# A trunk block: four sequence mixers, output projection and cross-attention

A Trainium2 kernel in Tile, and a series of changes to it. Each change is traced through the code, then its result is given.

The kernel normalises 1024 rows of 1024 columns, transposes them on the PE and keeps the operands of its projections as a high and a low F32R part, so that `mm3` forms a product from three matmuls. Projections feed several mixers, among them a chunked recurrence with 16 chunks (`cprep`, `cgram`, `cchain`, `cpost`) and an mLSTM (`mpre`, `mlstm`); results pass through DRAM scratch such as `yu`, `avd` and `zT`. Projection generators wait in `fillers`, and `fill(n)` advances them between the steps of a mixer so that their matmuls occupy the gaps. Inside `tc.manual_schedule(engines={PE})` the PE keeps the order in which the code issues its work, while the other engines may be reordered. Tracked tile accesses give the semaphores, and a tile's slot in a pool is freed once all its accessors are done.

## The inputs

The reference program's inputs, by name, type and shape:

~~~text
x: float32 [1, 1024, 1024]
mem: float32 [1, 256, 1024]
pre_norm_g: float32 [1, 1024]
post_norm_g: float32 [1, 1024]
w_in: float32 [1, 1024, 3724]
b_in: float32 [1, 3724]
conv_a: float32 [1, 4, 512]
norm_a_g: float32 [1, 256]
pool_w: float32 [1, 4, 64, 64]
pool_scale: float32 [1, 256]
shift_mu_c: float32 [1, 896]
decay_w0: float32 [1, 256]
decay_w2: float32 [1, 64, 256]
iclr_a0: float32 [1, 256]
iclr_a2: float32 [1, 64, 256]
key_k: float32 [1, 256]
key_a: float32 [1, 256]
bonus_u: float32 [1, 256]
gn_c_g: float32 [1, 256]
gn_c_b: float32 [1, 256]
qk_norm_d: float32 [1, 2, 64]
w_out: float32 [1, 1024, 1024]
mem_norm_g: float32 [1024]
xattn_pre_g: float32 [1, 1024]
xattn_post_g: float32 [1, 1024]
xattn_wq: float32 [1, 1024, 1024]
xattn_wkv: float32 [1, 1024, 2048]
xattn_wo: float32 [1, 1024, 1024]
~~~

## The kernel

This version passes the check below. Parts that the changes do not touch are left out, as marked.

~~~python
import math
from contextlib import ExitStack
import concourse.bass as bass
import concourse.tile as tile
from concourse import mybir
from concourse._compat import with_exitstack
F32 = mybir.dt.float32
F32R = mybir.dt.float32r
AF = mybir.ActivationFunctionType
ALU = mybir.AluOpType
AX = mybir.AxisListType
PSUM = bass.MemoryType.PSUM
DRAM = bass.MemoryType.DRAM
PE = mybir.EngineType.PE
S = 1024
D = 1024
NT = S // 128
EPS = 1e-6
GN_EPS = 64e-5
CDEC = 0.5 * math.exp(-0.5)
NEG = -1e30
O_AQ, O_AK, O_AV, O_AG, O_AZ = 0, 256, 512, 768, 776
O_BX, O_BZ = 1032, 1288
O_CR, O_CK, O_CV, O_CW, O_CZ = 1544, 1800, 2056, 2312, 2440
O_DQ, O_DK, O_DV, O_DF, O_DZ = 2696, 2952, 3208, 3464, 3468
def bcast(ap, n):
    return bass.AP(tensor=ap.tensor, offset=ap.offset, ap=[[0, 128], [1, n]])
@with_exitstack
def tile_trunk(ctx: ExitStack, tc: tile.TileContext, a, out, dbg=None):
    nc = tc.nc
    V, G, SC, T, SY = nc.vector, nc.gpsimd, nc.scalar, nc.tensor, nc.sync
    dbg = dbg or {}
    def dump(name, ap):
        if name in dbg:
            SY.dma_start(dbg[name], ap)
    cnt = [0]
    def nm(p):
        cnt[0] += 1
        return f"{p}_{cnt[0]}"
    class Pool:
        def __init__(self, name, tags, side="left", space=None):
            kw = {"side": side} if space is None else {"space": space}
            self.g = tc.tile_pool(name=name, bufs=1, reuse_waits="tile", **kw)
            self.p = self.g.__enter__()
            self.tags = tags
        def __call__(self, tag, shape, dt=F32):
            return self.p.tile(shape, dt, tag=tag, bufs=self.tags[tag], name=nm(tag))
        def one(self, name, shape, dt=F32):
            return self.p.tile(shape, dt, tag=name, bufs=1, name=name)
        def close(self):
            self.g.__exit__(None, None, None)
# ... lines 52 to 57 left out
    dp = ctx.enter_context(tc.tile_pool(name="dp", bufs=1, space=DRAM))
    def psum(**tags):
        cur["ps"] = {t_: Pool(nm("ps" + t_), {t_: n}, space=PSUM) for t_, n in tags.items()}
    def psum_close():
        for p_ in reversed(list(cur["ps"].values())):
            p_.close()
    def ps(tag, shape):
        return cur["ps"][tag](tag, shape)
    def f32(ap):
        return ap.bitcast(F32)
    def v3(t):
        return t.rearrange("p (a b) -> p a b", a=8)
    def h4(ap):
        return ap.rearrange("p (h v) -> p h v", h=4)
    def bc4(ap):
        return ap[:, :, None].to_broadcast([128, 4, 64])
    wcount = {"wr": 0, "wh": 0, "wl": 0}
    def wtile(kind, shape):
        dt = F32 if kind == "wr" else F32R
        n = wcount[kind]
        wcount[kind] += 1
        if cur["wp0"] is not None:
            a1, a0 = cur["wp"].tags[kind], cur["wp0"].tags[kind]
            if n % (a1 + a0) >= a1:
                return cur["wp0"](kind, shape, dt)
        return cur["wp"](kind, shape, dt)
# ... lines 84 to 100 left out
    def wpiece(wd, c0, n, kk, scale=None):
        v = wd.rearrange("(k p) c -> p k c", p=128)
        for q in range(0, 8, kk):
            hi, lo = wload(v[:, q:q + kk, c0:c0 + n], scale and scale[q:q + kk])
            for x in range(kk):
                yield q + x, hi[:, x, :], lo[:, x, :]
    def mm3(o, lh, ll, rh, rl, st, sp, skip=False):
        T.matmul(o, lh, rh, start=st, stop=False, skip_group_check=skip)
        T.matmul(o, lh, rl, start=False, stop=False, skip_group_check=skip)
        T.matmul(o, ll, rh, start=False, stop=sp, skip_group_check=skip)
    def rstd_pow(tag, ss, n, eps, w=1):
        r = base(tag, [128, w])
        G.tensor_scalar(r, ss, 1.0 / n, eps, op0=ALU.mult, op1=ALU.add)
        G.tensor_tensor(r, r, mhalf[:, 0:w], op=ALU.pow)
        return r
    def norm_rows(src, gbc, dst):
        r = base("tn", [128, 1])
        SC.activation(dst, src, AF.Square, accum_out=r)
        r = rstd_pow("tn", r, D, EPS)
        V.scalar_tensor_tensor(dst, src, r, gbc, op0=ALU.mult, op1=ALU.mult)
    def gload(pool, tag, ap):
        g = pool(tag, [128, 1024])
        SY.dma_start(g, bcast(ap, 1024))
        return g
    def split_evac(hi, lo, p, scale=None):
        if scale is None:
            SC.copy(hi, p)
            V.tensor_tensor(lo, p, f32(hi), op=ALU.subtract)
        else:
            SC.activation(hi, p, AF.Copy, scale=scale)
            V.scalar_tensor_tensor(lo, p, scale, f32(hi), op0=ALU.mult, op1=ALU.subtract)
    kTd = dp.tile([1024, 256], F32, name="kTd")
    dN = dp.tile([128, 32, 32], F32, name="dN")
    dTt = dp.tile([128, 32, 32], F32, name="dTt")
    dTn = dp.tile([128, 32, 32], F32, name="dTn")
    vwd = dp.tile([1024, 1024], F32, name="vwd")
    zT = dp.tile([1024, 1024], F32, name="zT")
    rT = dp.tile([1024, 1024], F32, name="rT")
    x1d = dp.tile([1024, 1024], F32, name="x1d")
    ybT = dp.tile([256, 1024], F32, name="ybT")
    yu = dp.tile([1024, 2, 256], F32, name="yu")
    avd = dp.tile([1024, 256], F32, name="avd")
    dvd = dp.tile([1024, 256], F32, name="dvd")
# ... lines 144 to 186 left out
    RS = m0.one("RS", [128, 2, 256])
# ... lines 188 to 192 left out
    def hslice(k, t0, n):
        q, t1 = 2 * (t0 // 512) + k // 4, t0 % 512
        return hTh[q][:, k % 4, t1:t1 + n], hTl[q][:, k % 4, t1:t1 + n]
    def xnorm(i):
        x_t = xp("x", [128, 1024])
        SY.dma_start(x_t, a["x"][0, i * 128:(i + 1) * 128, :])
        xn = xp("xn", [128, 1024])
        norm_rows(x_t, pg, xn)
        return xn
    def xtile(i, xn):
        ts = slice(i % 4 * 128, (i % 4 + 1) * 128)
        for q in range(2):
            p = ps("tr", [128, 4, 128])
            for k in range(4):
                T.transpose(p[:, k, :], xn[:, (4 * q + k) * 128:(4 * q + k + 1) * 128], ident)
            w = 2 * (i // 4) + q
            split_evac(hTh[w][:, :, ts], hTl[w][:, :, ts], p)
# ... lines 210 to 255 left out
    V.tensor_tensor(pd[:, 11:18], pc[:, 29:36], pc[:, 6:13], op=ALU.mult)
    def col(i):
        return pc[:, i:i + 1]
    invc = c2.one("invc", [128, 2, 17])
# ... lines 260 to 268 left out
    def vwprep(h):
        return [[wload(a["xattn_wo"][0, h * 256 + j * 128:h * 256 + (j + 1) * 128, q * 512:(q + 1) * 512]) for q in range(2)]
                for j in range(2)]
# ... lines 272 to 298 left out
    EE = [[pl(t_, [128, 2, 8, 2, 64]) for pl, t_ in ((eh, "t"), (cm, "ee"))] for _ in range(2)]
# ... lines 300 to 322 left out
    split_evac(lora[0], lora[1], raw)
    def run(g):
        for _ in g:
            pass
    fillers, after = [], []
    def defer(n, f):
        after.append([n, f])
    def fill(n):
        while n > 0 and fillers:
            try:
                w = next(fillers[0]) or 1
            except StopIteration:
                fillers.pop(0)
                continue
            n -= w
            for d in after:
                d[0] -= w
            for d in [d for d in after if d[0] <= 0]:
                after.remove(d)
                d[1]()
# ... lines 343 to 357 left out
    def ngemm_i(wd, c0, n, act, evac):
        w = list(wpiece(wd, c0, n, 2))
        for i in range(NT):
            p = ps("mm", [128, 512])
            for k, wh, wl in w:
                mm3(p[:, 0:n], *act(i, k), wh, wl, k == 0, k == 7)
            evac(i, p[:, 0:n])
    def ngemm_q(wd, c0, n, act, evac):
        w = []
        for i0, ni in ((0, 2), (2, 2), (4, 4)):
            p = [ps("mm", [128, 512]) for _ in range(ni)]
            for k, wh, wl in (wpiece(wd, c0, n, 2) if i0 == 0 else w):
                if i0 == 0:
                    w.append((k, wh, wl))
                for i in range(ni):
                    mm3(p[i][:, 0:n], *act(i0 + i, k), wh, wl, k == 0, k == 7)
# ... lines 374 to 377 left out
    def ngemm_h(wd, c0, act, evac, nt=4):
        w = []
        for t0 in range(0, NT, nt):
            p = [ps("mm", [128, 2, 256]) for _ in range(nt // 2)]
            for k, wh, wl in (w or wpiece(wd, c0, 256, 2)):
                if t0 == 0 and nt < NT:
                    w = w + [(k, wh, wl)]
                for i in range(nt):
                    mm3(p[i // 2][:, i % 2, :], *act(t0 + i, k), wh, wl, k == 0 and i % 2 == 0, k == 7, True)
                    yield
            for i in range(nt):
                evac(t0 + i, p[i // 2][:, i % 2, :])
    def hact(i, k):
        return hslice(k, i * 128, 128)
    shifted, act = [None] * 7, {}
    vpad = [None] * 2
    def cproj(i0, nt):
        def ev(c, p):
            i = i0 + c
            if 4 <= i < 6:
                r = cm("v", [128, 1152])
                G.memset(r[:, 0:64], 0.0)
                G.memset(r[:, 1088:1152], 0.0)
                vpad[i - 4] = r
                r = r[:, 64:1088]
            else:
                r = c1("rk", [128, 1024])
            for hf in range(2):
                act["cproj"] = SC.activation(r[:, hf * 512:(hf + 1) * 512], p[hf], AF.Identity, bias=col(6 + i), scale=pd[:, i:i + 1])
            V.tensor_tensor(r[:, 0:1], r[:, 0:1], pd[:, 11 + i:12 + i], op=ALU.subtract)
            V.scalar_tensor_tensor(r[:, 1:513], p[0], col(29 + i), r[:, 1:513], op0=ALU.mult, op1=ALU.add)
            V.scalar_tensor_tensor(r[:, 513:1024], p[1][:, 0:511], col(29 + i), r[:, 513:1024], op0=ALU.mult, op1=ALU.add)
            shifted[i] = r
        yield from tgemm(O_CR + i0 * 128, nt, ev)
    BK = [[None, None], [None, None]]
    EG = [None, None]
    BON = [None, None]
    PH = (slice(0, 64), slice(64, 128))
    KN, cwa = {}, []
    def cnorm(hf, j):
        ck, hs = shifted[2 + j], slice(hf * 512, (hf + 1) * 512)
        kk = c1("sq", [128, 512])
        SC.activation(kk, ck[:, hs], AF.Square, scale=col(40 + j))
        hi, lo = c1("sp", [128, 512], F32R), c1("sp", [128, 512], F32R)
        split_evac(hi, lo, kk)
        yield
        p = ps("sm", [128, 512])
        T.matmul(p, onesr, hi, start=True, stop=False)
        T.matmul(p, onesr, lo, start=False, stop=True)
        V.tensor_scalar(kk, p, 1e-24, None, op0=ALU.max)
        SC.activation(kk, kk, AF.Ln)
        act["cnorm"] = SC.activation(kk, kk, AF.Exp, scale=-0.5)
        V.scalar_tensor_tensor(kk, ck[:, hs], col(40 + j), kk, op0=ALU.mult, op1=ALU.mult)
        KN[hf, j] = kk
    def csplit(hf):
        cwa[:] = [c1("sp", [128, 512], F32R) for _ in range(2)]
        split_evac(cwa[0], cwa[1], shifted[6][:, hf * 512:(hf + 1) * 512])
    def cprep(hf, j):
        hs, js = slice(hf * 512, (hf + 1) * 512), slice(j * 128, (j + 1) * 128)
        cr, ck = shifted[j], shifted[2 + j]
        if j == 0:
            BON[hf] = cm("bon", [128, 4, 4])
            EG[hf] = cm("eg", [128, 2, 8])
        bk = cm("bk", [128, 8, 2, 64])
        BK[j][hf] = bk
        ep = c1("ep", [128, 8, 65])
        p = ps("sm", [128, 512])
        mm3(p, lora[0][0:64, js], lora[1][0:64, js], cwa[0][0:64], cwa[1][0:64], True, True)
        gc = c1("gc", [128, 512])
        SC.activation(gc, p, AF.Tanh, bias=col(36 + j), scale=0.5)
        p = ps("sm", [128, 512])
        mm3(p, lora[0][64:128, js], lora[1][64:128, js], cwa[0][64:128], cwa[1][64:128], True, True)
        ta = c1("ta", [128, 512])
        SC.activation(ta, p, AF.Tanh, bias=col(38 + j), scale=0.5)
        if hf == 0 and j == 1:
            csplit(1)
        V.tensor_scalar(gc, gc, 1.0, None, op0=ALU.add)
        V.tensor_tensor_scan(gc, smask.rearrange("p a b -> p (a b)"), gc, 0.0, op0=ALU.mult, op1=ALU.add)
        G.memset(ep[:, :, 0:1], 1.0)
        SC.activation(ep[:, :, 1:65], v3(gc), AF.Exp, scale=-CDEC)
        V.tensor_copy(EG[hf][:, j, :], ep[:, :, 64])
        act["cprep"] = SC.activation(gc, gc, AF.Exp, scale=CDEC)
        kk = KN.pop((hf, j))
        km = c1("km", [128, 512])
        V.tensor_scalar(km, ta, pd[:, 7 + j:8 + j], pd[:, 9 + j:10 + j], op0=ALU.mult, op1=ALU.add)
        V.tensor_tensor(km, ck[:, hs], km, op=ALU.mult)
        V.scalar_tensor_tensor(ta, ta, 1.0, gc, op0=ALU.add, op1=ALU.mult)
        for x in range(2):
            r = PH[x]
            e = EE[x][hf][r, j]
            V.scalar_tensor_tensor(e[:, :, x, :], v3(kk[r]), -1.0, ep[r, :, 0:64], op0=ALU.mult, op1=ALU.mult)
            V.tensor_tensor(e[:, :, 1 - x, :], v3(cr[r, hs]), ep[r, :, 1:65], op=ALU.mult)
            V.scalar_tensor_tensor(bk[r, :, x, :], v3(kk[r]), 0.5, v3(ta[r]), op0=ALU.mult, op1=ALU.mult)
            V.tensor_tensor(bk[r, :, 1 - x, :], v3(km[r]), v3(gc[r]), op=ALU.mult)
        V.scalar_tensor_tensor(kk, cr[:, hs], col(44 + j), km, op0=ALU.mult, op1=ALU.mult)
        yield
        bps = ps("sm", [128, 4, 2])
        for i in range(4):
            T.matmul(bps[:, i, :], kk[:, i * 128:(i + 1) * 128], ones2, start=True, stop=True)
        V.tensor_copy(BON[hf][:, :, 2 * j:2 * j + 2], bps)
    BQ = [None, None]
    TT = [None, None]
    def cgram(hf, n):
        bq = cc("bq", [128, 8, 2, 128])
        BQ[hf] = bq
        for cp in range(4):
            pp = [ps(t_, [128, 2, 2, 128]) for t_ in (("cw", "cs") if cp % 2 else ("sm", "sm"))]
            for j in range(2):
                for c2 in range(2):
                    c = cp * 2 + c2
                    for x in range(2):
                        r = PH[x]
                        T.matmul(pp[x][:, j, c2, :], BK[j][hf][r, c].rearrange("p a b -> p (a b)"),
                                 EE[x][hf][r, j, c].rearrange("p a b -> p (a b)"), start=True, stop=True)
            fill(n)
            for x in range(2):
                r, ro = PH[x], PH[1 - x]
                p = pp[x]
                V.tensor_tensor(bq[r, cp * 2:cp * 2 + 2].rearrange("p c j t -> p j c t"), p[r],
                                masks[x][r, None, None, :].to_broadcast([64, 2, 2, 128]), op=ALU.mult)
                V.tensor_tensor(EE[x][hf][ro, :, cp * 2:cp * 2 + 2].rearrange("p j c a b -> p j c (a b)"), p[ro],
                                masks[x][ro, None, None, :].to_broadcast([64, 2, 2, 128]), op=ALU.mult)
        for x in range(2):
            for b in range(2):
                q0 = hf * 64 + b * 32 + x * 16
                r0 = x * 64 + b * 32
                SY.dma_start(dN[q0:q0 + 16].rearrange("q s t -> s q t"),
                             bq[r0:r0 + 32, :, :, r0:r0 + 32].rearrange("p c j t -> p (c j) t"))
    def cinv():
        Nt = cc("n4", [128, 32, 32])
        SY.dma_start(Nt, dN)
        Tn = cc("n4", [128, 32, 32])
        G.memset(Tn, 0.0)
        G.memset(Tn.rearrange("p a b -> p (a b)")[:, ::33], 1.0)
        for j in range(31):
            m = 31 - j
            pr = cc("pr", [128, m, j + 1])
            V.tensor_tensor(pr, Nt[:, j, j + 1:32][:, :, None].to_broadcast([128, m, j + 1]),
                            Tn[:, j, 0:j + 1][:, None, :].to_broadcast([128, m, j + 1]), op=ALU.mult)
            V.tensor_tensor(Tn[:, j + 1:32, 0:j + 1], Tn[:, j + 1:32, 0:j + 1], pr, op=ALU.add)
        V.tensor_copy(Nt, Tn.rearrange("p a b -> p b a"))
        SY.dma_start(dTt, Nt)
        SY.dma_start(dTn, Tn)
    def tinv(hf):
        bq = BQ[hf]
        tt = cc("n4", [128, 16, 64])
        TT[hf] = tt
        t11 = cc("t11", [128, 16, 32])
        for x in range(2):
            b0, q0 = x * 64, hf * 64 + x * 16
            SY.dma_start(t11[b0:b0 + 32], dTn[q0:q0 + 16].rearrange("q s t -> s q t"))
            SY.dma_start(tt[b0:b0 + 32, :, 0:32], dTt[q0:q0 + 16].rearrange("q s t -> s q t"))
            SY.dma_start(tt[b0 + 32:b0 + 64, :, 32:64], dTt[32 + q0:48 + q0].rearrange("q s t -> s q t"))
            G.memset(tt[b0 + 32:b0 + 64, :, 0:32], 0.0)
        yield
        qs = cc("n4", [128, 16, 32])
        pq = ps("sm", [128, 16, 32])
        for x in range(2):
            b0 = x * 64
            for q in range(16):
                T.matmul(pq[b0 + 32:b0 + 64, q, :], bq[b0:b0 + 32, q // 2, q % 2, b0 + 32:b0 + 64], t11[b0:b0 + 32, q, :], start=True, stop=True)
        for b0 in (0, 64):
            SC.copy(qs[b0 + 32:b0 + 64], pq[b0 + 32:b0 + 64])
        yield
        p2 = ps("sm", [128, 16, 32])
        for x in range(2):
            b0 = x * 64
            for q in range(16):
                T.matmul(p2[b0:b0 + 32, q, :], qs[b0 + 32:b0 + 64, q, :], tt[b0 + 32:b0 + 64, q, 32:64], start=True, stop=True)
        for b0 in (0, 64):
            V.tensor_copy(tt[b0:b0 + 32, :, 32:64], p2[b0:b0 + 32])
    SV = [None] * 17
    IK = []
    ysb = [None]
    def cprop(c):
        if c < 16:
            SV[c] = cc("sv", [128, 4, 64])
        p = ps("sm", [128, 2, 128])
        for j in range(2):
            T.transpose(p[:, j, :], vpad[j][:, c * 64:c * 64 + 128], ident)
        if c < 16:
            SC.copy(SV[c][64:128, 0::2, :], p[64:128, :, 0:64])
        if c > 0:
            SC.copy(SV[c - 1][0:64, 1::2, :], p[0:64, :, 64:128])
    FA, FB, FC = 2, 2, 2
    NI = 62
    BN = {}
    def cbk(c):
        hf, cl = divmod(c, 8)
        BN[c] = cc("bn", [128, 2, 64])
        p = ps("sm", [128, 2, 128])
        for j in range(2):
            T.transpose(p[:, j, :], BK[j][hf][:, cl].rearrange("p a b -> p (a b)"), ident)
        for x in range(2):
            xs = slice(x * 64, (x + 1) * 64)
            SC.copy(IK[c % 2][PH[1 - x], x::2, :], p[PH[1 - x], :, xs])
            SC.copy(BN[c][PH[x]], p[PH[x], :, xs])
    def cchain(c):
        hf, cl = divmod(c, 8)
# ... lines 577 to 579 left out
        for h in range(4):
            j, x = divmod(h, 2)
            T.matmul(wy[:, h, :], EE[x][hf][:, j, cl].rearrange("p a b -> p (a b)"), sv[:, h, :], start=h == 0, stop=h == 3, skip_group_check=True)
        w = cc("w", [128, 4, 64])
        V.tensor_copy(w, wy)
# ... lines 585 to 590 left out
        for h in range(4):
            j, x = divmod(h, 2)
            T.matmul(pst[PH[x], j, :], ik[:, h, :], sv[:, h, :], start=j == 0, stop=True, skip_group_check=True)
        for h in range(4):
            j, x = divmod(h, 2)
            T.matmul(pu[PH[x], j, :], TT[hf][PH[x], cl * 2 + j, :], w[PH[x], h, :], start=False, stop=True, skip_group_check=True)
        u = cc("uu", [128, 2, 64])
        V.tensor_copy(u, pu)
        fill(FB)
        for h in range(4):
            j, x = divmod(h, 2)
            T.matmul(pst[PH[x], j, :], bn[PH[x], j, :], u[PH[x], j, :], start=False, stop=True, skip_group_check=True)
        if c < 15:
            for x in range(2):
                V.tensor_tensor(SV[c + 1][PH[x], x::2, :], pst[PH[x]], EG[hf][PH[x], :, cl:cl + 1].to_broadcast([64, 2, 64]), op=ALU.mult)
        for h in range(4):
            j, x = divmod(h, 2)
            T.matmul(wy[PH[1 - x], h, :], BQ[hf][PH[x], cl, j, (1 - x) * 64:(2 - x) * 64], u[PH[x], j, :], start=False, stop=True, skip_group_check=True)
        fill(FC)
        if par == 0:
            ysb[0] = cc("ysb", [128, 4, 64])
        for x in range(2):
            SC.copy(ysb[0][PH[par], x::2, :], wy[PH[1 - x], x::2, :])
        if par == 1:
            cpost(i, ysb[0].rearrange("p h v -> p (h v)"))
    def cpost(i, py):
        bv = cc("bv", [128, 256])
        p = ps("sm", [128, 256])
        for j in range(2):
            T.transpose(p[:, j * 128:(j + 1) * 128], shifted[4 + j][:, i * 128:(i + 1) * 128], ident)
        V.tensor_tensor(h4(bv), h4(p), bc4(BON[i // 4][:, i % 4, :]), op=ALU.mult)
        G.tensor_tensor(bv, bv, gn_b, op=ALU.add)
        mean = base("tc", [128, 4])
        V.tensor_reduce(mean, h4(py), AX.X, ALU.add)
        V.tensor_scalar(mean, mean, 1.0 / 64, None, op0=ALU.mult)
        yc = cc("yc", [128, 256])
        V.tensor_tensor(h4(yc), h4(py), bc4(mean), op=ALU.subtract)
        sq = cc("pr", [128, 256])
        SC.activation(sq, yc, AF.Square)
        ss = base("tc", [128, 4])
        V.tensor_reduce(ss, h4(sq), AX.X, ALU.add)
        r = rstd_pow("tc", ss, 64, GN_EPS, 4)
        G.tensor_tensor(h4(yc), h4(yc), bc4(r), op=ALU.mult)
        G.tensor_tensor(yc, yc, gn_g, op=ALU.mult)
        G.tensor_tensor(yc, yc, bv, op=ALU.add)
        SY.dma_start(yu[i * 128:(i + 1) * 128, 1, :], yc)
        dump(f"yC{i}", yc)
    def vgemm(c0, n, gc0, dst):
        ng = n - 256
        b = cm("bias", [128, 264])
        SY.dma_start(b[:, 0:n], bcast(b_in[c0:c0 + n], n))
        zz = []
        def ev(i, p):
            if i % 2 == 0:
                zz.append(cur["stg"]("zu", [128, 2, 256]))
            z, g = zz[-1][:, i % 2, :], gates[:, i, gc0:gc0 + ng]
            SC.copy(z, p[:, 0:256])
            SC.copy(g, p[:, 256:n])
            if i % 2:
                V.tensor_tensor(zz[-1], zz[-1], b[:, None, 0:256].to_broadcast([128, 2, 256]), op=ALU.add)
                g = gates[:, i - 1:i + 1, gc0:gc0 + ng]
                V.tensor_tensor(g, g, b[:, None, 256:n].to_broadcast([128, 2, ng]), op=ALU.add)
                SY.dma_start(dst[(i - 1) * 128:(i + 1) * 128, :].rearrange("(a p) c -> p a c", a=2), zz[-1])
        yield from ngemm_q(w_in, c0, n, hact, ev)
    def zgemm(c0, g, halves=False):
        def ev1(c, hf, p):
            r0 = g * 256 + c * 128
            u, th = cur["stg"]("zu", [128, 512]), cur["stg"]("zt", [128, 512])
            if hf:
                V.tensor_scalar(u, p, 0.5, col(48 + 2 * g + c), op0=ALU.mult, op1=ALU.add)
            else:
                SC.activation(u, p, AF.Identity, bias=col(48 + 2 * g + c), scale=0.5)
            SC.activation(th, u, AF.Tanh)
            V.scalar_tensor_tensor(u, th, 1.0, u, op0=ALU.add, op1=ALU.mult)
            SY.dma_start(zT[r0:r0 + 128, hf * 512:(hf + 1) * 512], u)
        def ev(c, p):
            for hf in range(2):
                ev1(c, hf, p[hf])
# ... lines 669 to 672 left out
        for hf in range(2):
            p = [ps("mm", [128, 512]) for _ in range(2)]
            for k, wh, wl in (wpiece(w_in, c0, 256, 2) if hf == 0 else w):
                if hf == 0:
                    w.append((k, wh, wl))
                for c in range(2):
                    cs = slice(c * 128, (c + 1) * 128)
# ... lines 680 to 684 left out
    def rgemm(c0, b0, r0, gcl=None, lag=None):
        us = []
        def put(t):
            c, hf = divmod(t, 2)
            SY.dma_start(rT[r0 + c * 128:r0 + (c + 1) * 128, hf * 512:(hf + 1) * 512], us[t])
        def square(t):
            sq = cur["stg"]("zt", [128, 512])
            SC.activation(sq, us[t], AF.Square)
            parts = [[cc(t_, [128, 256], F32R) for t_ in tags] for tags in (("bv", "yc"), ("ysb", "w"))]
            for q in range(2):
                qs = slice(q * 256, (q + 1) * 256)
                split_evac(parts[0][q], parts[1][q], sq[:, qs])
            defer(lag[t], lambda: norm(t, parts))
        def norm(t, parts):
            with tc.issue_after(act["ln"].ins):
                norm1(t, parts)
        def norm1(t, parts):
            p = ps("sm", [128, 512])
            for q in range(2):
                qs = slice(q * 256, (q + 1) * 256)
                T.matmul(p[:, qs], onesr, parts[0][q], start=True, stop=False)
                T.matmul(p[:, qs], onesr, parts[1][q], start=False, stop=True)
            if t < 3:
                square(t + 1)
            SC.activation(p, p, AF.Ln, bias=eps_n, scale=1.0 / 64)
            SC.activation(p, p, AF.Exp, scale=-0.5)
            V.scalar_tensor_tensor(us[t], us[t], col(gcl), p, op0=ALU.mult, op1=ALU.mult)
            put(t)
        def ev(c, p):
            for hf in range(2):
                u = cur["stg"]("zu", [128, 512])
                us.append(u)
                SC.activation(u, p[hf], AF.Identity, bias=col(b0 + c))
                if gcl is None:
                    put(2 * c + hf)
            if gcl is not None and c == 0:
                square(0)
        yield from tgemm(c0, 2, ev)
    fd = dp.tile([32, 128], F32, name="fd")
    cd = dp.tile([32, 128], F32, name="cd")
    def gaterows():
        gt = [cc("n4", [128, 1024]) for _ in range(2)]
        go = [0, 0]
        def carve(shape):
            n = 1
# ... lines 730 to 739 left out
        SC.activation(ga, ga, AF.Exp, scale=-1.0)
        SC.activation(ga, ga, AF.Ln, bias=1.0)
        gl = carve([128, NT, 8])
        V.tensor_scalar(gl, gates[:, :, 4:12], 0.0, None, op0=ALU.min)
# ... lines 744 to 751 left out
        R = carve([32, 3, 128])
# ... lines 753 to 764 left out
        p = ps("sm", [128, 3, 32])
        for q, s_ in enumerate((bc, mxr, Fl)):
            T.transpose(p[0:1, q, :], s_[:, 127:128], ident[0:32, 0:32])
        tr_ = carve([1, 3, 32])
# ... lines 769 to 785 left out
        p = ps("sm", [128, 8, 2, 2])
        T.matmul(p.rearrange("p i j x -> p (i j x)"), on[0:1, :], cr3[:, 3, 0:32], start=True, stop=True)
        for x in range(2):
            V.tensor_copy(decb[PH[x]].rearrange("p j i -> p i j"), p[PH[x], :, :, x])
        m_in, F_in, cL = (cc3[:, q:q + 1] for q in range(3))
        V.tensor_scalar(Fl, Fl, F_in, None, op0=ALU.add)
        SY.dma_start(fd, Fl)
        V.tensor_scalar(mxr, mxr, m_in, -1.0, op0=ALU.max, op1=ALU.mult)
        SY.dma_start(cd, mxr)
        SC.activation(st[:, 1], st[:, 0], AF.Exp, bias=cL)
        SC.activation(st[:, 2], mxr, AF.Exp, bias=m_in)
        V.tensor_tensor(tmp, mxr, bc, op=ALU.subtract)
        SC.activation(st[:, 3], tmp, AF.Exp)
# ... lines 799 to 805 left out
    def aconv():
        for jt in range(4):
            if jt % 2 == 0:
                aqk.append(eh("t", [128, 2, 1024]))
            o = aqk[-1][:, jt % 2, :]
            u = cc("n4", [128, 1024])
            SY.dma_start(u, rT[512 + jt * 128:640 + jt * 128, :])
            for c0 in (0, 512):
                SC.activation(o[:, c0:c0 + 512], u[:, c0:c0 + 512], AF.Copy, scale=col(13 + 12 + jt))
                for d in range(1, 4):
                    b = max(c0, d)
                    V.scalar_tensor_tensor(o[:, b:c0 + 512], u[:, b - d:c0 + 512 - d], col(13 + 4 * (3 - d) + jt),
                                           o[:, b:c0 + 512], op0=ALU.mult, op1=ALU.add)
                yield
            for c0 in (0, 512):
                SC.activation(u[:, c0:c0 + 512], o[:, c0:c0 + 512], AF.Tanh)
                V.scalar_tensor_tensor(o[:, c0:c0 + 512], u[:, c0:c0 + 512], 1.0, o[:, c0:c0 + 512], op0=ALU.add, op1=ALU.mult)
    pr0 = tc.cur_priority
    tc.keep_in_program_order(SC.preload_act_table_set("natural_log_exp_and_others"))
    with tc.manual_schedule(engines={PE}):
        run(cproj(6, 1))
        run(cproj(2, 2))
        fillers += [cproj(0, 2), cproj(4, 2), vgemm(O_DV, 260, 8, dvd)]
        gs = [cnorm(hf, j) for hf in range(2) for j in range(2)]
        for g in gs:
            next(g)
            fill(6)
            run(g)
        fill(9)
        with tc.issue_after(act["cnorm"].ins), tc.issue_after(act["cproj"].ins):
            SC.activation(shifted[6][0:64, :], shifted[6][0:64, :], AF.Tanh)
            csplit(0)
        fill(5)
        gs = [cprep(hf, j) for hf in range(2) for j in range(2)]
        for n, g in enumerate(gs):
            with tc.issue_after(act["cnorm"].ins):
                next(g)
            if g is gs[-1]:
                act["ln"] = tc.keep_in_program_order(SC.preload_act_table_set("natural_log_exp_and_others"))
            fill(15)
            if n:
                run(gs[n - 1])
        fill(8)
        run(gs[-1])
        c1.close()
        fillers += [rgemm(O_DQ, 66, 0, 46, (7, 5, 5, 5)), rgemm(O_DK, 68, 256, 47, (4, 3, 3, 2)), vgemm(O_AV, 264, 0, avd), rgemm(O_AQ, 0, 512)]
        cc = Pool("cc", {"bq": 2, "n4": 4, "pr": 1, "t11": 1, "sv": 3, "ik": 2, "bn": 2, "w": 1, "uu": 1,
                         "bv": 1, "yc": 1, "ysb": 1})
        for _ in range(2):
            t = cc("ik", [128, 4, 64])
            for x in range(2):
                V.tensor_copy(t[PH[x], x::2, :], ident[PH[x], None, x * 64:(x + 1) * 64].to_broadcast([64, 2, 64]))
            IK.append(t)
        cprop(0)
        V.memset(SV[0][0:64, 0::2, :], 0.0)
        V.memset(SV[0][64:128, 1::2, :], 0.0)
        cgram(0, 2)
        cgram(1, 2)
        cinv()
        ti = [tinv(0), tinv(1)]
        next(ti[0])
        fill(NI)
        next(ti[0])
        fill(4)
        run(ti[0])
        fill(3)
        fillers += [rgemm(O_AK, 2, 768), zgemm(O_CZ, 2)]
        gr, ac = gaterows(), aconv()
        tc.cur_priority = 150000
        cprop(1)
        cbk(0)
        for c in range(16):
# ... lines 878 to 882 left out
            if c >= 9:
                next(ac, None)
        run(ac)
        while fillers:
            fill(1)
    tc.cur_priority = 300000
    cc.close()
    cm.close()
    psum_close()
    psum(mm=4, ml=3, px=1)
    cur["stg"].close()
    cur["stg"] = Pool("stg", {"zu": 4, "zt": 1}, side="right")
    da = Pool("da", {"q": 4, "k": 4, "kl": 4})
    am = Pool("am", {"v": 2, "e": 3, "nu": 2, "hh": 2, "hsq": 1, "ks": 2})
    na_g = am.one("na_g", [128, 256])
    SY.dma_start(na_g, bcast(a["norm_a_g"][0], 256))
    poolw = am.one("poolw", [128, 2, 128])
    SY.dma_start(poolw, a["poolbd"])
    Cst = am.one("Cst", [128, 2, 65])
    V.memset(Cst, 0.0)
    def gk(q, i, h=None):
        return gcol[:, q, 4 * i:4 * i + 4] if h is None else gcol[:, q, 4 * i + h:4 * i + h + 1]
    ab = Pool("ab", {"u": 6})
    aqT, akT = [[t[:, q, :] for q in range(2)] for t in aqk]
    av = [am("v", [128, 4, 65]) for _ in range(2)]
    for q in range(2):
        V.memset(av[q][:, :, 64:65], 1.0)
    def mpre(i):
        ts = slice(i * 128, (i + 1) * 128)
        vt = av[i % 2]
        SY.dma_start(vt[:, :, 0:64], avd[i * 128:(i + 1) * 128, :].rearrange("p (h v) -> p h v", h=4))
        e = am("e", [128, 4, 128])
        SY.dma_start(e, bass.AP(tensor=cd.tensor, offset=cd.offset + 512 * i, ap=[[0, 128], [128, 4], [1, 128]]))
        V.tensor_tensor(e, e, maskA[:, None, :].to_broadcast([128, 4, 128]), op=ALU.add)
        for h in range(4):
            SC.activation(e[:, h, :], e[:, h, :], AF.Exp, bias=gk(0, i, h))
        pp = [ps("ml", [128, 2, 128]) for _ in range(2)]
        for j in range(2):
            for x in range(2):
                T.matmul(pp[x][:, j, :], akT[j][PH[x], ts], aqT[j][PH[x], ts], start=True, stop=True)
        for x in range(2):
            V.scalar_tensor_tensor(e[:, x::2, :], pp[x], 0.125, e[:, x::2, :], op0=ALU.mult, op1=ALU.mult)
        return vt, e
    def mlstm(i, vt, e):
        ts = slice(i * 128, (i + 1) * 128)
        pn = ps("ml", [128, 4, 65])
        for h in range(4):
            T.matmul(pn[:, h, :], e[:, h, :], vt[:, h, :], start=True, stop=True)
        nu = am("nu", [128, 4, 65])
        SC.copy(nu, pn)
        if i > 0:
            pi = [ps("ml", [128, 2, 65]) for _ in range(2)]
            for j in range(2):
                for x in range(2):
                    T.matmul(pi[x][:, j, :], aqT[j][PH[x], ts], Cst[PH[x], j, :], start=True, stop=True)
            for h in range(4):
                V.scalar_tensor_tensor(nu[:, h, :], pi[h % 2][:, h // 2, :], gk(2, i, h), nu[:, h, :], op0=ALU.mult, op1=ALU.add)
        dn = base("tm", [128, 4])
        SC.activation(dn, nu[:, :, 64], AF.Abs)
        V.tensor_tensor(dn, dn, gk(3, i), op=ALU.max)
        V.reciprocal(dn, dn)
        hh = am("hh", [128, 256])
        V.tensor_tensor(h4(hh), nu[:, :, 0:64], bc4(dn), op=ALU.mult)
        sq = am("hsq", [128, 256])
        SC.activation(sq, hh, AF.Square)
        ss = base("tm", [128, 4])
        V.tensor_reduce(ss, h4(sq), AX.X, ALU.add)
        r = rstd_pow("tm", ss, 64, EPS, 4)
        V.tensor_tensor(h4(hh), h4(hh), bc4(r), op=ALU.mult)
        G.tensor_tensor(hh, hh, na_g, op=ALU.mult)
        SY.dma_start(yu[i * 128:(i + 1) * 128, 0, :], hh)
        if i < NT - 1:
            p = ps("ml", [128, 256])
            for j in range(2):
                T.transpose(p[:, j * 128:(j + 1) * 128], akT[j][:, ts], ident)
            fill(GB)
            ks = am("ks", [128, 256])
            V.tensor_tensor(h4(ks), h4(p), bc4(gk(1, i)), op=ALU.mult)
            pc_ = ps("ml", [128, 2, 65])
            for h in range(4):
                j, hp = h // 2, (h % 2) * 64
                T.matmul(pc_[hp:hp + 64, j, :], ks[:, h * 64:(h + 1) * 64], vt[:, h, :], start=True, stop=True)
            for j in range(2):
                V.scalar_tensor_tensor(Cst[:, j, :], Cst[:, j, :], decb[:, j, i:i + 1], pc_[:, j, :], op0=ALU.mult, op1=ALU.add)
    ub = []
    def bgemm():
        def ev(j, p):
            u = ab("u", [128, 1024])
            ub.append(u)
            for hf in range(2):
                SC.activation(u[:, hf * 512:(hf + 1) * 512], p[hf], AF.Identity, bias=col(4 + j))
        yield from tgemm(O_BX, 2, ev)
    def bpool(j):
# ... lines 976 to 986 left out
        for x in range(2):
            r, y = PH[x], sm[x]
            V.tensor_tensor(y[r, 0:16], y[r, 0:16], invc[r, j, 0:16], op=ALU.mult)
            V.tensor_tensor(u[r, 0:16], y[r, 0:16], u[r, 0:16], op=ALU.subtract)
# ... lines 991 to 994 left out
        for hf in range(2):
            hs = slice(hf * 512, (hf + 1) * 512)
            q = ps("ml", [128, 512])
            T.matmul(q, poolw[:, j, :], u[:, hs], start=True, stop=True)
            V.scalar_tensor_tensor(zb[:, hs], q, col(64 + j), zb[:, hs], op0=ALU.mult, op1=ALU.mult)
        SY.dma_start(ybT[j * 128:(j + 1) * 128, :], zb)
    qst, kh, kl = [None] * 4, [None] * 4, [None] * 4
    def foxop(n):
        h = n % 4
        r2 = PH[1 - h % 2]
        raw = ab("u", [128, 1024])
        for r in PH:
            SY.dma_start(raw[r], rT[(n // 4) * 256 + h * 64:(n // 4) * 256 + (h + 1) * 64, :])
        hi = da("k" if n >= 4 else "q", [128, 1024], F32R)
# ... lines 1009 to 1013 left out
        else:
            V.tensor_tensor(hi[r2], raw[r2], f32(hi[r2]), op=ALU.subtract)
            qst[h] = hi
    fillers += [bgemm(), zgemm(O_BZ, 1), zgemm(O_AZ, 0)]
    G0, G1, GA, GB, GC = 14, 7, 2, 3, 4
    bp = [bpool(0), bpool(1)]
    with tc.manual_schedule(engines={PE}):
# ... lines 1021 to 1032 left out
        next(bp[1])
        run(bp[0])
        next(bp[1])
        fill(4)
# ... lines 1037 to 1067 left out
    def tload(i):
        ts = slice(i * 128, (i + 1) * 128)
        pool = p0 if i == 0 or i % 2 else cur["pro"]
        lds[i], zts[i] = pool("ld", [128, 2, 256]), pool("zt", [128, 8, 128])
        SY.dma_start(lds[i], yu[i * 128:(i + 1) * 128])
        SY.dma_start(zts[i][:, 0:2], zTv[:, 0:2, ts])
        SY.dma_start(zts[i][:, 2:4], yBv[:, :, ts])
        SY.dma_start(zts[i][:, 4:8], zTv[:, 4:8, ts])
# ... lines 1076 to 1121 left out
    def fav(g):
        i, j = g // 4, g % 4 // 2
        pos[i, j] = p = ps("pa", [128, 128])
        for s in range(i + 1):
            for x in range(2):
                h = 2 * j + x
                T.matmul(p[PH[x]], dv[s // 4][:, s % 4, h * 64:(h + 1) * 64], pts[g - 1 + x][:, s, :], start=s == 0, stop=s == i, skip_group_check=True)
        del pts[g], pts[g - 1]
# ... lines 1130 to 1143 left out
    def wout(q):
        for k4 in range(2):
            wh, wl = hT("h", [128, 4, 512], F32R), hT("l", [128, 4, 512], F32R)
            for x in range(4):
                k = 4 * k4 + x
                raw = cur["stg"]("zu", [128, 512]) if k % 2 else wtile("wr", [128, 512])
                SY.dma_start(raw, a["w_out"][0, k * 128:(k + 1) * 128, q * 512:(q + 1) * 512])
                woh[k, q], wol[k, q] = wh[:, x, :], wl[:, x, :]
                SC.copy(woh[k, q], raw)
                (G if k % 3 == 1 else V).tensor_tensor(wol[k, q], raw, f32(woh[k, q]), op=ALU.subtract)
# ... lines 1154 to 1227 left out
        def xload(i):
            xt = ax("x", [128, 1024])
            SY.dma_start(xt, x1d[i * 128:(i + 1) * 128, :])
            return xt
        def xT(i, xt, tags="tr lg"):
            ts = slice(i % 4 * 128, (i % 4 + 1) * 128)
            for q in range(2):
                p = ps(tags.split()[q], [128, 4, 128])
                for k in range(4):
                    T.transpose(p[:, k, :], xt[:, (q * 4 + k) * 128:(q * 4 + k + 1) * 128], ident)
                w = 2 * (i // 4) + q
                split_evac(xTh[w][:, :, ts], xTl[w][:, :, ts], p)
# ... lines 1240 to 1252 left out
        def xslice(k, t0):
            q = 2 * (t0 // 512) + k // 4
            return xTh[q][:, k % 4, :], xTl[q][:, k % 4, :]
# ... lines 1256 to 1271 left out
        def kload(g):
            raw = qp("kr", [128, 2, 256])
            SY.dma_start(raw, kTd[g * 256:(g + 1) * 256, :].rearrange("(c p) m -> p c m", p=128))
            hi, lo = qp("k", [128, 2, 256], F32R), qp("k", [128, 2, 256], F32R)
            split_evac(hi, lo, raw)
            return hi, lo
# ... lines 1278 to 1294 left out
        def prob(g, i):
            e = es.pop((g, i))
            p = ps("tr", [128, 2, 128])
            for q in range(2):
                T.transpose(p[:, q, :], e[:, q * 128:(q + 1) * 128], ident)
            split_evac(pact[i][0][:, 2 * g:2 * g + 2, :], pact[i][1][:, 2 * g:2 * g + 2, :], p)
        def tact(acts):
            return lambda i, k: (acts[i][0][:, k, :], acts[i][1][:, k, :])
# ... lines 1303 to 1313 left out
        def ev3(i, p):
            evo(0, i, p)
# ... lines 1316 to 1350 left out
    def last(i):
        for q in range(2):
            qs = slice(q * 512, (q + 1) * 512)
            V.scalar_tensor_tensor(o3[i][:, qs], o3[i][:, qs], ss3[i][:, 3:4], xt3[i][:, qs], op0=ALU.mult, op1=ALU.add)
            SY.dma_start(out[0, i * 128:(i + 1) * 128, qs], o3[i][:, qs])
# ... lines 1356 to 1365 left out
_INS = ["x", "mem", "pre_norm_g", "post_norm_g", "w_in", "b_in", "norm_a_g", "decay_w2", "iclr_a2", "gn_c_g", "gn_c_b",
        "w_out", "xattn_post_g", "xattn_wq", "xattn_wkv", "xattn_wo", "cols", "poolbd"]
def _pack(a):
    import numpy as np
    b = a["b_in"][0]
    rows = [b[O_AQ:O_AQ + 512], b[O_BX:O_BX + 256], b[O_CR:O_CR + 768], b[O_CW:O_CW + 128], a["conv_a"][0], a["shift_mu_c"][0],
            a["decay_w0"][0], a["iclr_a0"][0], a["key_k"][0], a["key_a"][0], a["bonus_u"][0],
            np.tile(a["qk_norm_d"][0], (1, 2)), b[O_AZ:O_AZ + 256], b[O_BZ:O_BZ + 256], b[O_CZ:O_CZ + 256], b[O_DZ:O_DZ + 256],
# ... lines 1374 to 1381 left out
def kernel(**inputs):
# ... lines 1383 to 1388 left out
    for name in _INS:
        arr = np.ascontiguousarray(inputs[name])
        arrays[f"in_{name}_dram"] = arr
        aps[name] = nc.dram_tensor(f"in_{name}_dram", arr.shape, mybir.dt.from_np(arr.dtype), kind="ExternalInput").ap()
    out = nc.dram_tensor("out_0_dram", (1, S, D), F32, kind="ExternalOutput").ap()
# ... lines 1394 to 1398 left out
~~~

## The check

Each version is built for the chip and then run in the instruction-level simulator with its race detector on. The run must end, and the outputs must be finite and agree with the reference within bounds. A version can fail by a data race (a PSUM bank conflict among them), a semaphore race, a deadlock, NaN or inf, wrong values, a read of memory that it has not written, or a refusal by the build. The simulator fills memory that was never written with NaN and refuses most reads of bytes that still belong to an earlier tile. Tile gives a tile its slot at its first write; tiles of one tag take their slots in the order in which the code first writes them, while other ready work may be reordered; a deadlock over slots is found when the kernel is built.

## Change 1, to the kernel above

~~~diff
--- before.py
+++ after.py
@@ -466,9 +466,9 @@
             r = PH[x]
             e = EE[x][hf][r, j]
             V.scalar_tensor_tensor(e[:, :, x, :], v3(kk[r]), -1.0, ep[r, :, 0:64], op0=ALU.mult, op1=ALU.mult)
-            V.tensor_tensor(e[:, :, 1 - x, :], v3(cr[r, hs]), ep[r, :, 1:65], op=ALU.mult)
+            G.tensor_tensor(e[:, :, 1 - x, :], v3(cr[r, hs]), ep[r, :, 1:65], op=ALU.mult)
             V.scalar_tensor_tensor(bk[r, :, x, :], v3(kk[r]), 0.5, v3(ta[r]), op0=ALU.mult, op1=ALU.mult)
-            V.tensor_tensor(bk[r, :, 1 - x, :], v3(km[r]), v3(gc[r]), op=ALU.mult)
+            G.tensor_tensor(bk[r, :, 1 - x, :], v3(km[r]), v3(gc[r]), op=ALU.mult)
         V.scalar_tensor_tensor(kk, cr[:, hs], col(44 + j), km, op0=ALU.mult, op1=ALU.mult)
         yield
         bps = ps("sm", [128, 4, 2])
~~~

In `cprep`, the two products that fill the `1 - x` halves of `EE` and `bk` move from the Vector engine to GpSimd. Two things are to be checked: whether every operand of the moved products lies in SBUF, and whether the matmuls in `cgram` and the next users of the `ep`, `gc` and `km` slots wait for GpSimd to finish.

`bk` comes from `cm`; `ep`, `gc`, `km` and `cr`, which is `shifted[j]`, come from `c1`. `EE` comes from `eh` and `cm` and is a matmul operand, so it lies in SBUF. GpSimd already writes both other pools, with `G.memset(ep[:, :, 0:1], 1.0)` and `G.memset(r[:, 0:64], 0.0)`. The Trainium skill (GPSIMD Engine Reference) bars GpSimd from PSUM; the PSUM tiles `p` of `cprep` are read only by the two `Tanh` activations. The moved products read `ep[r, :, 1:65]`, not the column that GpSimd set, so neither reads a GpSimd result. All operands lie in SBUF.

Dependencies follow tracked accesses, whichever engine makes them. In `cgram` the matmuls read `BK[j][hf][r, c]` and `EE[x][hf][r, j, c]`, so each waits for the Vector half `x` and the GpSimd half `1 - x`. The slots of `ep`, `gc` and `km` are released after all accessors, the GpSimd reads included, so the next tiles of those tags wait too. The products need only Scalar and Vector results, so no circle with the fixed PE order arises.

Verdict: it passes the check.

Result: the version passed the check.

## Change 2, to the kernel above

~~~diff
--- before.py
+++ after.py
@@ -916,12 +916,11 @@
         V.tensor_tensor(e, e, maskA[:, None, :].to_broadcast([128, 4, 128]), op=ALU.add)
         for h in range(4):
             SC.activation(e[:, h, :], e[:, h, :], AF.Exp, bias=gk(0, i, h))
-        pp = [ps("ml", [128, 2, 128]) for _ in range(2)]
-        for j in range(2):
-            for x in range(2):
-                T.matmul(pp[x][:, j, :], akT[j][PH[x], ts], aqT[j][PH[x], ts], start=True, stop=True)
         for x in range(2):
-            V.scalar_tensor_tensor(e[:, x::2, :], pp[x], 0.125, e[:, x::2, :], op0=ALU.mult, op1=ALU.mult)
+            p = ps("ml", [128, 2, 128])
+            for j in range(2):
+                T.matmul(p[:, j, :], akT[j][PH[x], ts], aqT[j][PH[x], ts], start=True, stop=True)
+            V.scalar_tensor_tensor(e[:, x::2, :], p, 0.125, e[:, x::2, :], op0=ALU.mult, op1=ALU.mult)
         return vt, e
     def mlstm(i, vt, e):
         ts = slice(i * 128, (i + 1) * 128)
~~~

In `mpre`, the pair of `ml` tiles `pp` becomes one tile `p` per `x`, filled by its two matmuls and then multiplied into `e` before the next is taken. Two things are to be checked: whether each `ml` tile can get its slot without waiting on a matmul later in the fixed PE order, and whether `p[:, j, :]` meets head `2 * j + x` in `e[:, x::2, :]`.

`psum(mm=4, ml=3, px=1)` gives `ml` three slots. Each `p` has three accessors: two adjacent matmuls and one `V.scalar_tensor_tensor`. That read also needs `e`, made from `cd`, `maskA` and four `Exp` calls with `bias=gk(0, i, h)`, none of them an output of the score matmuls. If the second `p` had to take the first one's slot, the release would need, of the score matmuls, only the two in front of it. Neighbouring `ml` tiles are freed the same way: `pn` by `SC.copy(nu, pn)`, the transposes by `ks`, `pc_` by the `Cst` update. No slot waits on later PE work.

`e[:, x::2, :]` selects heads `x` and `x + 2`, so position `j` is head `2 * j + x`. `p[:, j, :]` contracts the 64 partitions `PH[x]` of `akT[j]` and `aqT[j]`, the placement that `j, hp = h // 2, (h % 2) * 64` also uses. Both matmuls share one bank; by the Trainium skill (PSUM — Partial Sum Buffer) the second `start=True` clears bits, not data, and nothing accumulates later. All four heads are paired correctly, each once.

Verdict: it passes the check.

Result: the version passed the check.

## Change 3, to the kernel above

~~~diff
--- before.py
+++ after.py
@@ -931,12 +931,13 @@
         nu = am("nu", [128, 4, 65])
         SC.copy(nu, pn)
         if i > 0:
-            pi = [ps("ml", [128, 2, 65]) for _ in range(2)]
-            for j in range(2):
-                for x in range(2):
-                    T.matmul(pi[x][:, j, :], aqT[j][PH[x], ts], Cst[PH[x], j, :], start=True, stop=True)
-            for h in range(4):
-                V.scalar_tensor_tensor(nu[:, h, :], pi[h % 2][:, h // 2, :], gk(2, i, h), nu[:, h, :], op0=ALU.mult, op1=ALU.add)
+            for x in range(2):
+                pi = ps("ml", [128, 2, 65])
+                for j in range(2):
+                    T.matmul(pi[:, j, :], aqT[j][PH[x], ts], Cst[PH[x], j, :], start=True, stop=True)
+                for j in range(2):
+                    h = 2 * j + x
+                    V.scalar_tensor_tensor(nu[:, h, :], pi[:, j, :], gk(2, i, h), nu[:, h, :], op0=ALU.mult, op1=ALU.add)
         dn = base("tm", [128, 4])
         SC.activation(dn, nu[:, :, 64], AF.Abs)
         V.tensor_tensor(dn, dn, gk(3, i), op=ALU.max)
~~~

In `mlstm`, the inter-chunk term takes one `ml` tile `pi` per `x`, filled and added into `nu` before the next, instead of two tiles held together. Two things are to be checked: whether `pi[:, j, :]` is paired with the `nu` and `gk` columns of its own head, and whether each `pi` finds an `ml` slot without waiting on later PE work.

For each `x`, `pi[:, j, :]` contracts partitions `PH[x]` of `aqT[j]` with `Cst[PH[x], j, :]`. `Cst` is filled from `pc_[hp:hp + 64, j, :]` with `j, hp = h // 2, (h % 2) * 64`, so that block belongs to head `2 * j + x`. The new line `h = 2 * j + x` then picks `nu[:, h, :]` and `gk(2, i, h)`, column `4 * i + h`. `x = 0` covers heads 0 and 2, `x = 1` heads 1 and 3, each once. A `pi` is 2 × 65 fp32, 520 bytes in a 2 KiB bank. Under the Trainium skill (PSUM — Partial Sum Buffer) the second `start=True` clears written-bits only, so the first result stays. The pairing holds.

Tag `ml` has three slots. `pn` may hold one until `SC.copy(nu, pn)`, the first `pi` one and the second `pi` one. The readers of a `pi` are two Vector adds, which need its own two matmuls and `nu`; `nu` needs `pn`, whose matmuls stand earlier in the PE order. Every release therefore depends on PE work already issued, and the later `Cst` update waits for all four matmuls that read `Cst`.

Verdict: it passes the check.

Result: the version passed the check.

## Change 4, to the kernel above

~~~diff
--- before.py
+++ after.py
@@ -608,6 +608,7 @@
             T.matmul(wy[PH[1 - x], h, :], BQ[hf][PH[x], cl, j, (1 - x) * 64:(2 - x) * 64], u[PH[x], j, :], start=False, stop=True, skip_group_check=True)
         fill(FC)
         if par == 0:
+            cstore()
             ysb[0] = cc("ysb", [128, 4, 64])
         for x in range(2):
             SC.copy(ysb[0][PH[par], x::2, :], wy[PH[1 - x], x::2, :])
@@ -633,8 +634,12 @@
         G.tensor_tensor(h4(yc), h4(yc), bc4(r), op=ALU.mult)
         G.tensor_tensor(yc, yc, gn_g, op=ALU.mult)
         G.tensor_tensor(yc, yc, bv, op=ALU.add)
-        SY.dma_start(yu[i * 128:(i + 1) * 128, 1, :], yc)
-        dump(f"yC{i}", yc)
+        ypend.append((i, yc))
+    ypend = []
+    def cstore():
+        if ypend:
+            i, yc = ypend.pop()
+            SY.dma_start(yu[i * 128:(i + 1) * 128, 1, :], yc)
     def vgemm(c0, n, gc0, dst):
         ng = n - 256
         b = cm("bias", [128, 264])
~~~

The store of `yc` into `yu` moves from `cpost` to a new `cstore`, called from `cchain` when `par == 0`, and the `dump` call goes. Two things are to be checked: whether every `yc` put into `ypend` is stored before `tload` reads its rows of `yu`, and whether no other tile of tag `yc` is first written between a `cpost` and its `cstore`.

The loop runs `c` from 0 to 15. `cpost` is called where `par == 1`, so it appends `(i, yc)` eight times, at `c` = 1, 3, up to 15, for `i` = 0 to 7. `cstore` is introduced by this diff, and its one call stands under `if par == 0:`, at `c` = 0, 2, up to 14. At `c` = 0 `ypend` is empty; the seven calls from `c` = 2 to 14 store `i` = 0 to 6. The entry appended at `c` = 15 has no even chunk behind it and stays in the list.

Rows 896 to 1023 of `yu[:, 1, :]` are thus never stored. `tload(7)` loads the whole 128 × 2 × 256 block: `mlstm` stored index 0, but index 1 still holds the NaN of unwritten memory. A chip would read whatever bytes those rows held instead of `yc`.

Tag `yc` has one slot in `cc`. The next `cpost` comes one chunk after the `cstore`, and any other `yc` tile waits for a release that includes the store. That place holds; the missing eighth store puts NaN into the load.

Verdict: it produces NaN or inf.

Result: the version produced NaN or inf.

~~~text
NonfiniteError: yu_78 has 32768 nan elements, 50%
~~~

## Change 5, to the kernel above

~~~diff
--- before.py
+++ after.py
@@ -848,7 +848,7 @@
         fill(8)
         run(gs[-1])
         c1.close()
-        fillers += [rgemm(O_DQ, 66, 0, 46, (7, 5, 5, 5)), rgemm(O_DK, 68, 256, 47, (4, 3, 3, 2)), vgemm(O_AV, 264, 0, avd), rgemm(O_AQ, 0, 512)]
+        fillers += [rgemm(O_DQ, 66, 0, 46, (7, 5, 5, 5)), rgemm(O_DK, 68, 256, 47, (4, 3, 3, 2)), rgemm(O_AQ, 0, 512)]
         cc = Pool("cc", {"bq": 2, "n4": 4, "pr": 1, "t11": 1, "sv": 3, "ik": 2, "bn": 2, "w": 1, "uu": 1,
                          "bv": 1, "yc": 1, "ysb": 1})
         for _ in range(2):
~~~

The filler `vgemm(O_AV, 264, 0, avd)` is removed from the second list of `fillers`, and the other three entries stay in order. Two things are to be checked: whether every row of `avd` is written before `mpre` loads it into `vt`, and whether the columns of `gates` that `gaterows` reads, `4:12` among them, are all written before that read.

`vgemm` stores its pairs of row tiles with `SY.dma_start(dst[(i - 1) * 128:(i + 1) * 128, :]...`, and the removed filler is the call with `dst` equal to `avd`. `mpre` still loads `avd[i * 128:(i + 1) * 128, :]` into `vt[:, :, 0:64]`, so all 1024 rows lose their producer. This is a fault, but a later one: `mpre` is traced after `tc.cur_priority = 300000`, with pool `am` opened after `cc.close()`, while `gaterows` belongs to the chain at 150000 and uses `cc`.

In `vgemm`, `ng = n - 256` and the copy goes to `gates[:, i, gc0:gc0 + ng]`. The remaining `vgemm(O_DV, 260, 8, dvd)` writes 4 columns, `8:12`. The removed call had `n` = 264 and `gc0` = 0: it wrote 8 columns, `0:8`, from `w_in` columns 768 (`O_AG`) to 775.

`gaterows` reads `gates[:, :, 4:12]` into `gl`. Of those 8 columns, `8:12` are written and `4:8` are not, in each of the 8 row tiles. No wait can help, because the producer is gone: the read takes unwritten bytes of `gates`. A chip would take whatever bytes `gates` held as gate values.

Verdict: it reads memory that it has not written, or goes out of bounds.

Result: the version read memory that it had not written, or went out of bounds.

~~~text
RuntimeError: Attempt to read data for sbuf tensor gates_1005 (id: 180) accessed memory that's partially uninitialized
~~~
